# A change to a kernel

A Trainium2 kernel in raw Bass. Each change is traced through the code before it is run; then its result is given, and at the end why.

## The inputs

From the reference program:

~~~python
D_MODEL = 1024
BATCH = 1
SEQ = 256
DEPTH = 2
HEAD_DIM = 64
MEM_DIM = D_MODEL // 4
MEM_HEADS = MEM_DIM // HEAD_DIM
MEM_LEN = 256
FOX_DIM = D_MODEL - MEM_DIM
FOX_HEADS = FOX_DIM // HEAD_DIM
CONV_DIM = D_MODEL - MEM_DIM
CONV_WIDTH = 31
Q_BLOCK = 128
D_FF = ((8 * D_MODEL // 3 + 127) // 128) * 128
N_EXPERTS = 8
TOP_K = 2
EXPERT_FF = 7 * D_MODEL // 2
EXPERT_BLOCK = 128
N_FOX = (DEPTH + 1) // 2
N_CONV = DEPTH // 2
EPS = 1e-6
NEG_INF = -1e30
DEPTH_2 = 1
CHUNK = 64
N_DIFF_HEADS = 4
N_SB_HEADS = 8
DIFF_WIDTH = N_DIFF_HEADS * 2 * HEAD_DIM
SB_WIDTH = N_SB_HEADS * HEAD_DIM
MIX_WIDTH = DIFF_WIDTH + SB_WIDTH
IN_WIDTH = 3 * MIX_WIDTH
D_FF_2 = 4 * D_MODEL
ROPE_THETA = 10000.0
NORM_EPS = 1e-6
N_MOD = 6
_drawn_inputs = setup_inputs
def setup_inputs(seed=0):
    out = dict(first_inputs(seed))
    for name, value in second_inputs(seed + 1).items():
        if name != "x":
            out[name + "_2"] = value
    return out
def setup_inputs(seed=0):
    import zlib
    import numpy as np
    out = dict(_drawn_inputs(seed))
    spreads = {}
    factors = {'norm_mix': 3.631,
     'norm_mem': 8.0,
     'g_mq': 8.0,
     'g_mk': 8.0,
     'fox_g_q': 8.0,
     'fox_g_k': 7.895,
     'conv_b_in': 3.987,
     'conv_dw_b': 3.052,
     'conv_ln_g': 4.541,
     'conv_ln_b': 5.178,
     'ada_b_2': 3.416,
     'mix_norm_g_2': 8.0,
     'lambda_q1_2': 8.0,
     'lambda_k1_2': 8.0,
     'lambda_k2_2': 8.0,
     'diff_subln_g_2': 158.892,
     'ffn_norm_g_2': 18.603,
     'final_norm_g_2': 23.795}
    for name, (base, spread) in spreads.items():
        noise = np.random.default_rng([zlib.crc32(name.encode()), seed]).standard_normal(out[name].shape)
        drawn = base * np.exp(spread * noise) if base else spread * noise
        out[name] = __import__('jax').numpy.asarray(drawn.astype(out[name].dtype))
    for name, factor in factors.items():
        out[name] = (out[name] * factor).astype(out[name].dtype)
    return out
~~~

## The kernel

This version passes the check below. Parts that the changes do not touch are left out, as marked.

~~~python
from contextlib import ExitStack
import numpy as np
import concourse.bass as bass
from concourse import mybir
F32 = mybir.dt.float32
F32R = mybir.dt.float32r
I32 = mybir.dt.int32
U32 = mybir.dt.uint32
ALU = mybir.AluOpType
ACT = mybir.ActivationFunctionType
AX_X = mybir.AxisListType.X
P = 128
D = 1024
KT = D // P
T = 256
TT = T // P
# ... lines 17 to 21 left out
CONV = 768
CT = CONV // P
TAPS = 31
PAD = TAPS - 1
# ... lines 26 to 30 left out
E = 8
EFF = 3584
EFT = EFF // P
CAP = 128
EXTRA = 3
MAXBLK = E + EXTRA
# ... lines 37 to 44 left out
C_ID, C_HEAD, C_ONES = 0, P, 2 * P
C_EPS = 3 * P
C_ROT = C_EPS + 1
# ... lines 48 to 110 left out
def with_modulation(order):
    out, n = [], 0
    for name in order:
        out.append(name)
        if name[0] == "d" and n < ADA_UNITS:
            per = 3 if int(name[1:]) % 3 == 0 else 2
# ... lines 117 to 126 left out
UNITS = UNITS_A + UNITS_B
NUMBER = {name: n for n, name in enumerate(UNITS)}
SPLIT = [name for name in UNITS if not name.startswith("ada")]
POS = {name: p for p, name in enumerate(SPLIT)}
QK_UNITS = ["mk0", "mq0", "fq0", "fq1", "fq2", "fk0", "fk1", "fk2", "mk1", "mq1"]
U0 = len(UNITS_A)
POS0 = len([name for name in UNITS_A if name in POS])
# ... lines 134 to 140 stand in the diff
        self.fills, self.drains, self.at = [0] * 8, [0] * 8, {}
    def add(self, name, bank, own_signal=False, own_drain=False):
        assert name not in self.at, name
        self.at[name] = (bank, self.fills[bank] + 1, self.drains[bank])
        if not own_drain:
            self.drains[bank] += 1
        if not own_signal:
            self.fills[bank] += 1
def build(nc, x_dram, mem_dram, c_dram, cst_dram, cols_dram, main_dram, moe_dram, out):
    ctx = ExitStack()
    with ctx:
        def sb(name, shape, dt=F32):
            return ctx.enter_context(nc.sbuf_tensor(name, shape, dt))
        sems = {}
        def sem(name):
            if name not in sems:
                sems[name] = ctx.enter_context(nc.semaphore(name))
            return sems[name]
# ... lines 159 to 165 left out
        hT = sb("hT", [P, KT, T])
        big = sb("big", [P, 8192])
# ... lines 168 to 176 left out
        nmx = sb("nmx", [P, 3, TT])
        ssum = sb("ssum", [P, 3, TT])
        rsum = sb("rsum", [P, 3, TT])
        gq8 = sb("gq8", [P, 3])
        mod = sb("mod", [P, 48])
        gs = sb("gs", [P, 2, KT])
        lam = sb("lam", [P, 8])
        mx8 = sb("mx8", [P, TT, 8])
        ix8 = sb("ix8", [P, TT, 8], U32)
        lg = sb("lg", [P, TT, E])
# ... lines 187 to 192 stand in the diff
        pexp = sb("pexp", [P, 32])
        etab = sb("etab", [1, 16], I32)
        nbt = sb("nbt", [1, 2], I32)
        warm_out = sb("warm_out", [P, 12])
        def cc(at, n=P):
            return cst[:, at:at + n]
        ident, headones, ones, rot = cc(C_ID), cc(C_HEAD), cc(C_ONES), cc(C_ROT)
# ... lines 200 to 202 left out
        def view(at, a, b, base=None):
            return (big if base is None else base)[:, at:at + a * b].rearrange("p (a b) -> p a b", a=a)
# ... lines 205 to 207 left out
        mem0 = view(0, KT, T)
        x_sq = big[:, 6144:8192]
        upad = view(0, CT, PAD + T)
        cacc = view(1792, CT, T)
        abuf = view(3328, CT, T)
        mem1 = view(3328, KT, T)
        q1 = view(4864, 2, T)
        mkz1 = view(5376, MEM_HEADS, T)
        mv1 = view(6400, TT, MEM)
        c_row = big[:, 6400:6400 + D]
# ... lines 218 to 223 stand in the diff
        scat_b = big[:, 5632:5632 + T]
        sb_l = view(2048, 4, 3 * P)
        normed = view(0, KT, T, sqz)
        selh = sqz[:, 0:FOX_HEADS * P].rearrange("p (h m) -> p h m", h=FOX_HEADS)
        negc = sqz[:, FOX_HEADS * P:FOX_HEADS * P + T]
        xgh = flat(xh)[:, 0:KT * CAP].rearrange("p (a b) -> p a b", a=KT)
        xgl = flat(xl)[:, 0:KT * CAP].rearrange("p (a b) -> p a b", a=KT)
        sg = att_p
        sb_b = view(0, 4, 3 * P, sqz)
# ... lines 233 to 235 left out
        sb_a = att_flat[:, 768:1536].rearrange("p (a b) -> p a b", a=2)
        def pair_of(t, j):
            return t[:, 2 * j:2 * j + 2, :].rearrange("p a b -> p (a b)")
# ... lines 239 to 244 stand in the diff
        S.add("nsum0", 6)
        product("mk0", 0)
# ... lines 247 to 263 left out
        def add_maps(kinds):
            first = len(maps)
# ... lines 266 to 321 left out
        for j in range(4):
            S.add(f"ztok{j}", j)
        S.add("mcum", 5)
        S.add("krow", 4)
        for j in range(2):
            S.add(f"gather{j}", MOE_BANK[f"G{j}"][0], own_drain=True)
# ... lines 328 to 334 stand in the diff
        for j, name in enumerate(WIN):
            product(name, (1 + j) % 4)
# ... lines 337 to 364 left out
        def bank(name):
            return ps[:, S.at[name][0], :]
# ... lines 367 to 370 left out
        def wait_filled(eng, name):
            b, k, _ = S.at[name]
            eng.wait_ge(sem(f"filled{b}"), k)
        def wait_drained(eng, name):
            b, _, k = S.at[name]
            eng.wait_ge(sem(f"drained{b}"), k + 1)
# ... lines 377 to 382 left out
        def wait_done(eng, name, nb=None):
            eng.wait_ge(sem("unit_done"), past_moe(POS[name] + 1, nb))
        def wait_loaded(eng, n, nb=None):
# ... lines 386 to 404 left out
        def _(sp):
            def load(n, nb=None):
                if n >= RAW:
                    before = UNITS[n - RAW]
                    if before not in POS:
                        sp.wait_ge(sem("ada_done"), int(before[3:]) + 1)
                    elif n >= U0 + RAW or n < U0:
                        sp.wait_ge(sem("lo_ready"), past_moe(POS[before] + 1, nb))
                    else:
                        sp.wait_ge(sem("lo_ready"), past_moe(POS0 + n - U0 - RAW + 1, nb))
                src = main_dram[n:n + 1, :, :].rearrange("a p f -> p (a f)")
                sp.dma_start(raw[:, n % RAW, :], src).then_inc(sem(f"ring_loaded{n % RAW}"), 16)
            def load_expert(j, e):
                s = (U0 + j) % RAW
                src = moe_dram[e, j:j + 1, :, :].rearrange("a b p f -> p (a b f)")
                sp.dma_start(raw[:, s, :], src).then_inc(sem(f"ring_loaded{s}"), 16)
            load(0)
            sp.dma_start(flat(mem0), mem_dram).then_inc(sem("ld_mem"), 16)
            sp.dma_start(cst[:, 0:C_ROT], cst_dram[:, 0:C_ROT]).then_inc(sem("ld_cst"), 16)
            sp.dma_start(cols[:, :], cols_dram).then_inc(sem("ld_cols"), 16)
# ... lines 425 to 435 stand in the diff
            with sp.Fori(0, last) as i:
                e = sp.value_load(etab[0:1, bass.ds(i + 1, 1)], min_val=0, max_val=E - 1)
# ... lines 438 to 443 stand in the diff
                k = KT // 2 * half
                wait_raw(sp, "final", k + KT // 2 - 1)
                sp.dma_start(out[:, T * k:T * (k + KT // 2)],
                             sqz[:, T * k:T * (k + KT // 2)]).then_inc(sem("stored"), 16)
            sp.wait_ge(sem("stored"), 32)
        @block.gpsimd
        def _(pool):
            def zero_keys(keys, name):
                pool.memset(keys[:, :, :], 0.0).then_inc(sem(name), 1)
            def subtract_hi(name, src=normed):
                for k in range(POOL_TILES[name]):
                    wait_hi(pool, name, k)
                    pool.tensor_tensor(xl[:, k, :], src[:, k, :], xh[:, k, :].bitcast(F32),
                                       ALU.subtract).then_inc(sem("norm_lo_pool"), 1)
# ... lines 458 to 463 left out
            def normalise(rng):
                for a in rng:
                    w0, w1 = (P, 3 * P) if maps[a]["kind"] != "mem" else (T, 2 * T)
# ... lines 467 to 471 left out
            normalise(fox_maps)
            pool.wait_ge(sem("att_pv"), len(fox_maps))
# ... lines 474 to 480 stand in the diff
                pool.tensor_tensor(al[:, c % 2, :], sg[:, c % 2, :], ah[:, c % 2, :].bitcast(F32),
                                   ALU.subtract).then_inc(sem("hid_lo"), 1)
# ... lines 483 to 485 left out
                if name == f"u{FF0_CH - 1}":
                    subtract_hi("mem1")
# ... lines 488 to 495 stand in the diff
            normalise(diff_maps)
            sbm = cc(C_SBM)
# ... lines 498 to 511 left out
        def _(act):
            step = [0]
            def link(ins):
                step[0] += 1
                ins.then_inc(sem("act_step"), 1)
                act.wait_ge(sem("act_step"), step[0])
# ... lines 518 to 534 left out
            def square(src, dst, j):
                act.activation(dst[:, 512 * j:512 * j + 512], pair_of(src, j), ACT.Square).then_inc(sem("norm_sq"), 1)
# ... lines 537 to 747 left out
            for j in range(4):
                wait_filled(act, f"ztok{j}")
                act.activation(z_tok[:, j // 2, 512 * (j % 2):512 * (j % 2) + 512], bank(f"ztok{j}"),
                               ACT.Copy).then_inc(drained(f"ztok{j}"), 1)
            act.wait_ge(sem("gate_diff"), 1)
            act.activation(pexp[:, 0:2], pexp[:, 0:2], ACT.Exp).then_inc(sem("gate_exp"), 1)
            for j in range(2):
                wait_filled(act, f"gather{j}")
                act.activation(four_of(xgh, j), bank(f"gather{j}"), ACT.Copy).then_inc(sem("gather_hi"), 1)
            act.wait_ge(sem("moe_plan"), 2)
            nb = act.value_load(nbt[0:1, 0:1], min_val=E, max_val=MAXBLK)
            with act.Fori(0, nb) as i:
# ... lines 760 to 764 left out
                def turned_hi(c):
                    b, per, use = MOE_BANK[f"T{c}"]
                    act.wait_ge(sem(f"moe_filled{b}"), i * per + use + 1)
                    act.activation(ah[:, c % 2, :], ps[:, b, :], ACT.Copy).then_inc(sem("moe_hid_hi"), 1)
                for j, (kind, c, half) in enumerate(MOE_ORDER):
                    if kind == "g" and half == 1:
                        act.wait_ge(sem("unit_done"), i * MOE_UNITS + POS0 + j + 1)
                        act.activation(sg[:, c % 2, :], ps[:, 2 * (c % 2), :], ACT.Silu).then_inc(sem("moe_silu"), 1)
                    split_next(j)
                    if kind == "g" and half == 1 and c >= 1:
                        turned_hi(c - 1)
                    if (kind, c, half) == ("d", MOE_CH - 2, 1):
                        turned_hi(MOE_CH - 1)
                        for g in range(2):
# ... lines 779 to 784 stand in the diff
            warm(ACT.Sqrt)
            for j in range(4):
                wait_drained(act, f"scat{j}")
                square(hT, sqz, j)
# ... lines 789 to 799 left out
            for j in range(2):
                wait_done(act, f"sq{j}", nb)
                act.activation(pair_of(qT, 2 + j), bank(f"sq{j}"), ACT.Copy, scale=SCALE).then_inc(drained(f"sq{j}"), 1)
# ... lines 803 to 820 left out
            for j in range(2):
                for g in range(2):
                    wait_drained(act, f"pv{diff_maps[0] // 2 + 2 * j + g}")
                act.activation(att_pT[:, j, :], pair_of(qT, j), ACT.Square).then_inc(sem("sub_sq"), 1)
# ... lines 825 to 867 left out
        def _(pe):
            mm = nc.tensor.matmul
# ... lines 870 to 891 left out
            def head_sum(k):
                pe.wait_ge(sem("qk_sq"), k + 1)
                claim(pe, f"qsum{k}")
                mm(bank(f"qsum{k}"), headones, att_pT[:, k % 2, :], start=True, stop=True).then_inc(filled(f"qsum{k}"), 1)
# ... lines 896 to 925 left out
            def down(name, acc, c, last, count, nb=None):
# ... lines 927 to 930 left out
                pe.wait_ge(sem("hid_lo"), count)
# ... lines 932 to 944 left out
            mm(bank("lam")[:, 0:2], ones, lam[:, 0:2], start=True, stop=True).then_inc(filled("lam"), 1)
# ... lines 946 to 970 left out
            def attention(rng, meanwhile=None):
                n, a0 = len(rng), rng[0]
                for i in range(n + PV_LAG):
# ... lines 974 to 991 left out
                    if 0 <= i - PV_LAG < n:
# ... lines 993 to 1000 left out
                        last = m["kind"] != "diff" or a % 2 == 1
                        mm(o[:, 0:T], m["v"][0], pT[:, 0:T], start=not second, stop=False, skip_group_check=True)
                        if m["kind"] == "mem":
                            ins = mm(o[:, 0:T], m["v"][1], pT[:, T:2 * T], start=False, stop=last,
                                     skip_group_check=True)
                        else:
                            ins = mm(o[:, P:T], m["v"][1], pT[:, T:T + P], start=False, stop=last,
                                     skip_group_check=True)
# ... lines 1009 to 1052 left out
            for c in range(CT):
                if c < CT_PE:
                    wait_drained(pe, f"conv{c}")
                else:
                    pe.wait_ge(sem("conv_tap"), DVE_TAPS - CT + c + 1)
# ... lines 1058 to 1066 left out
            for j in range(4):
                by_channels(f"co{j}", ready=(lambda k: pe.wait_ge(sem("conv_lo"), min(k + 1, CT))) if j == 0 else None)
# ... lines 1069 to 1079 left out
            mm(b[:, 0:E], tri, M[0], start=True, stop=True)
            mm(b[:, E:2 * E], ones, M[0], start=True, stop=False)
            mm(b[:, E:2 * E], tri, M[1], start=False, stop=True)
            mm(b[:, 2 * E:3 * E], ones, M[0], start=True, stop=False)
            mm(b[:, 2 * E:3 * E], ones, M[1], start=False, stop=True).then_inc(filled("mcum"), 1)
            by_token(3)
            def as_rows(name, src):
                claim(pe, name)
                for a in range(2):
                    for t in range(TT):
# ... lines 1090 to 1097 stand in the diff
                        ins = mm(psum[:, CAP * c:CAP * c + CAP], z_tok[:, t, P * (4 * j + c):P * (4 * j + c) + P],
                                 sel[:, t, :], start=(t == 0), stop=(t == TT - 1))
                return ins
            for j in range(4):
                wait_drained(pe, f"ztok{j}")
            pe.wait_ge(sem("moe_sel"), TT)
# ... lines 1104 to 1117 stand in the diff
            with pe.Fori(0, nb) as i:
                def unit(j, k):
                    p = POS0 + j
                    pe.wait_ge(sem("lo_ready"), i * MOE_UNITS + p + 1)
                    return [w[:, p % SPL, :].rearrange("p (k n) -> p k n", k=k) for w in (wh, wl)]
                def spare(use):
                    b, per, at = MOE_BANK[use]
                    pe.wait_ge(sem(f"moe_drained{b}"), i * per + at + 1)
                    return ps[:, b, :], sem(f"moe_filled{b}")
                def spare_drained(use):
                    b, per, at = MOE_BANK[use]
                    pe.wait_ge(sem(f"moe_drained{b}"), i * per + at + 2)
                def turned(c):
                    pe.wait_ge(sem("moe_prod"), i * MOE_CH + c + 1)
                    psum, done = spare(f"T{c}")
# ... lines 1133 to 1141 stand in the diff
                        pe.wait_ge(sem(f"moe_drained{b}"), i * len(MOE_USES[b]) + 1)
                    if kind in "gu":
                        b = 2 * (c % 2) + (kind == "u")
                        w = unit(j, 4)
                        for k in range(4):
                            x = [t[:, 4 * half + k, :] for t in (xgh, xgl)]
                            ins = exact(ps[:, b, :], x, (w[0][:, k, :], w[1][:, k, :]), half == 0 and k == 0,
                                        half == 1 and k == 3)
                    else:
                        w = unit(j, 2)
                        if half == 0:
                            spare_drained(f"T{c}")
                            if c == 0:
                                pe.wait_ge(sem("moe_y"), i * 2 + 1)
                                for b in (4, 5):
                                    pe.wait_ge(sem(f"drained{b}"), before_moe[b])
                        for k in range(2):
                            s = slice(P * (2 * half + k), P * (2 * half + k) + P)
                            for o in range(2):
                                n = slice(512 * o, 512 * o + 512)
                                ins = exact(ps[:, 4 + o, :], (ah[:, c % 2, s], al[:, c % 2, s]),
                                            (w[0][:, k, n], w[1][:, k, n]), c == 0 and half == 0 and k == 0,
                                            c == MOE_CH - 1 and half == 1 and k == 1)
# ... lines 1165 to 1187 stand in the diff
                if name[1] == "v":
                    by_tokens(name, nb)
                else:
                    by_channels(name, nb, arriving("mix2") if j == 0 else None)
                if 1 <= j <= 4:
                    wait_drained(pe, ROPED[j - 1])
                    claim(pe, f"rot{j - 1}")
                    mm(bank(f"rot{j - 1}"), rot, att_pT[:, (j - 1) % 2, :], start=True,
# ... lines 1196 to 1200 left out
            def sb_scores(i):
# ... lines 1202 to 1204 left out
                mm(s[:, T:T + P], k[:, P:T], q[:, P:T], start=True, stop=True).then_inc(filled(f"sbs{i}"), 1)
            for i in (*pair(0), *pair(1)):
                sb_scores(i)
            for j in range(2):
                pe.wait_ge(sem("sub_sq"), j + 1)
                claim(pe, f"sub{j}")
                mm(bank(f"sub{j}"), ones, att_pT[:, j, :], start=True, stop=True).then_inc(filled(f"sub{j}"), 1)
            for g in range(SB_PAIRS + 1):
                for i in pair(g):
# ... lines 1214 to 1218 left out
                    mm(x[:, T:T + P], sufx, m[:, T:T + P], start=True, stop=True,
                       skip_group_check=True).then_inc(filled(f"sbx{i}"), 1)
                for i in pair(g + 2):
                    sb_scores(i)
                for i in pair(g - 1):
# ... lines 1224 to 1229 left out
                    mm(o[:, P:T], v[1], sb_a[:, i % 2, T:T + P], start=False, stop=True,
                       skip_group_check=True).then_inc(sem("sb_pv"), 1)
# ... lines 1232 to 1245 left out
        def _(dve):
            V = nc.vector
            step = [0]
            def link(ins):
                step[0] += 1
                ins.then_inc(sem("dve_step"), 1)
                dve.wait_ge(sem("dve_step"), step[0])
            def stt(out_, in0, scalar, in1, op0, op1):
                return V.scalar_tensor_tensor(out=out_, in0=in0, scalar=scalar, in1=in1, op0=op0, op1=op1)
# ... lines 1255 to 1285 left out
            def norm_shifted(name, gain, scale, at):
                for k in range(KT + 2):
# ... lines 1288 to 1290 left out
                    if k >= 2:
                        t = k - 2
                        wait_hi(dve, name, t)
                        stt(xl[:, t, :], normed[:, t, :], mod[:, at + t:at + t + 1], xh[:, t, :].bitcast(F32), ALU.add,
                            ALU.subtract).then_inc(sem("norm_lo_dve"), 1)
# ... lines 1296 to 1336 left out
            stt(lsf[:, 0, :, :], lsf[:, 0, :, :], 0.0, lsf[:, 1, :, :], ALU.min,
                ALU.subtract).then_inc(sem("fox_logf"), 1)
            split_after("mq0")
            for j in range(6):
                split_after(UNITS_A[3 + j])
                if j == 0:
                    qk_scale("mq0", [(qT[:, 6:8, :], 0, P, gq8[:, 1:2])])
                    wait_lo(dve, "x")
                    V.tensor_copy(selh, ident[:, 0:FOX_HEADS].unsqueeze(2).broadcast_to([P, FOX_HEADS, P])).then_inc(
# ... lines 1346 to 1406 left out
            def residual(name, j):
                h2 = pair_of(hT, j)
                V.tensor_tensor(h2, h2, bank(name), ALU.add).then_inc(drained(name), 1)
# ... lines 1410 to 1419 left out
            def modulation(j):
# ... lines 1421 to 1425 left out
                for o in range(2):
                    ins = V.scalar_tensor_tensor(out=w[:, o, :], in0=w[:, o, :], scalar=1.0, in1=c_row, op0=ALU.mult,
# ... lines 1428 to 1451 left out
            stt(gs[:, 0, :], mod[:, 8:16], 1.0, gains(V_MIX2), ALU.add, ALU.mult)
            stt(gs[:, 1, :], mod[:, 32:40], 1.0, gains(V_FFN2), ALU.add, ALU.mult).then_inc(sem("gs_ready"), 1)
            wait_drained(dve, "lam")
            link(V.tensor_tensor(lam[:, 5:6], lam[:, 3:4], lam[:, 2:3], ALU.subtract))
            link(V.tensor_scalar(lam[:, 6:7], lam[:, 5:6], LAMBDA_INIT, None, ALU.subtract))
            link(V.tensor_scalar(lam[:, 7:8], col(V_SUB), 1.0 - LAMBDA_INIT, None, ALU.mult))
            split_after("mk1")
            norm_lo("mix1")
            split_after("mv1")
            dve.wait_ge(sem("keys1_zeroed"), 1)
# ... lines 1462 to 1467 stand in the diff
                    V.tensor_tensor(upad[:, 2 * j - 6:2 * j - 4, PAD:PAD + T], abuf[:, 2 * j - 6:2 * j - 4, :],
                                    cacc[:, 2 * j - 6:2 * j - 4, :], ALU.mult).then_inc(sem("glu"), 1)
# ... lines 1470 to 1473 left out
            def convolve(first, last):
                for n in range(first, last):
                    tap, c = n // (CT - CT_PE), CT_PE + n % (CT - CT_PE)
# ... lines 1477 to 1480 left out
                    else:
                        dve.wait_ge(sem("conv_tap"), n - (CT - CT_PE) + 1)
# ... lines 1483 to 1493 left out
            for c in range(CT):
                V.tensor_tensor(cacc[:, c, :], cacc[:, c, :], rn[:, :], ALU.subtract).then_inc(sem("ln_centred"), 1)
# ... lines 1496 to 1524 left out
            marks = plan_f[:, 0, :]
            V.tensor_tensor(marks, oh[:, 0, :, :].rearrange("p a b -> p (a b)"),
                            oh[:, 1, :, :].rearrange("p a b -> p (a b)"), ALU.add).then_inc(sem("moe_marks"), 1)
            V.tensor_tensor(pexp[:, 0:2].unsqueeze(2), mx8[:, :, 1:2], mx8[:, :, 0:1],
                            ALU.subtract).then_inc(sem("gate_diff"), 1)
# ... lines 1530 to 1533 left out
            V.tensor_copy(plan_f[:, 2, 0:E], bank("mcum")[:, 2 * E:3 * E]).then_inc(drained("mcum"), 1)
# ... lines 1535 to 1547 left out
            link(V.tensor_tensor(two(9), two(8), plan_f[:, 7, 0:E].unsqueeze(1).broadcast_to([P, TT, E]), ALU.mult))
            link(V.tensor_tensor(plan_f[:, 10, :], plan_f[:, 9, :], pos, ALU.add))
            link(V.tensor_scalar(plan_f[:, 11, 0:E], ei, float(CAP), None, ALU.mult))
            link(V.tensor_tensor(two(12), two(10), plan_f[:, 11, 0:E].unsqueeze(1).broadcast_to([P, TT, E]), ALU.add))
            for a in range(2):
                r = plan_f[:, 13 + a, :].rearrange("p (a b) -> p a b", a=TT)
                link(V.tensor_tensor(r, oh[:, a, :, :], two(12), ALU.mult))
                ins = V.tensor_reduce(kcol[:, a, :], r, AX_X, ALU.add)
                if a == 0:
# ... lines 1557 to 1579 stand in the diff
            link(V.tensor_scalar(pexp[0:1, 16:16 + EXTRA], pexp[0:1, 16:16 + EXTRA], float(E - 1), None, ALU.min))
            V.tensor_copy(etab[0:1, 0:E], cst[0:1, C_EI:C_EI + E])
            V.tensor_copy(etab[0:1, E:E + EXTRA], pexp[0:1, 16:16 + EXTRA]).then_inc(sem("moe_plan"), 1)
            V.tensor_copy(nbt[0:1, 0:1], pexp[0:1, 8:9])
            V.tensor_scalar(nbt[0:1, 1:2], pexp[0:1, 8:9], -1.0, None, ALU.add).then_inc(sem("moe_plan"), 1)
            dve.wait_ge(sem("gate_exp"), 1)
            link(V.tensor_scalar(pexp[:, 2:4], pexp[:, 0:2], 1.0, None, ALU.add))
# ... lines 1587 to 1592 stand in the diff
                dve.wait_ge(sem("gather_hi"), j + 1)
                rest(four_of(xgl, j), bank(f"gather{j}"),
                     four_of(xgh, j)).then_inc(sem(f"moe_drained{MOE_BANK[f'G{j}'][0]}"), 1)
            wait_filled(dve, "grow")
            V.tensor_copy(krow[:, 2:4, :].rearrange("p a b -> p (a b)"), bank("grow")).then_inc(drained("grow"), 1)
# ... lines 1598 to 1604 stand in the diff
                def split_next(j):
                    n, p = U0 + j + SPL, POS0 + j + SPL
                    dve.wait_ge(sem("hi_ready"), i * MOE_UNITS + p + 1)
                    rest(wl[:, p % SPL, :], raw[:, n % RAW, :], wh[:, p % SPL, :]).then_inc(sem("lo_ready"), 1)
                def turned_lo(c):
# ... lines 1610 to 1620 stand in the diff
                        dve.wait_ge(sem("moe_silu"), i * MOE_CH + c + 1)
                        V.tensor_tensor(sg[:, c % 2, :], sg[:, c % 2, :], ps[:, 2 * (c % 2) + 1, :],
                                        ALU.mult).then_inc(sem("moe_prod"), 1)
# ... lines 1624 to 1642 stand in the diff
                            b = MOE_BANK[f"G{g}"][0]
                            dve.wait_ge(sem("gather_hi"), i * 2 + 2 + g + 1)
                            rest(four_of(xgl, g), ps[:, b, :], four_of(xgh, g)).then_inc(sem(f"moe_drained{b}"), 1)
            for j in range(4):
                wait_filled(dve, f"scat{j}")
                residual(f"scat{j}", j)
# ... lines 1649 to 1697 left out
            for g in range(SB_PAIRS):
# ... lines 1699 to 1704 left out
                for i in pair(g):
                    if i >= 4:
                        dve.wait_ge(sem("sb_exp"), i - 3)
                    stt(sb_b[:, i % 4, :], bank(f"sbs{i}")[:, 0:3 * P], 0.0, sb_l[:, i % 4, :], ALU.min,
                        ALU.subtract).then_inc(drained(f"sbs{i}"), 1)
# ... lines 1710 to 1712 left out
                stt(qT[:, g, :], qT[:, g, :], lam[:, 7:8], r, ALU.mult, ALU.mult).then_inc(sem("sub_out"), 1)
                for i in pair(g):
                    wait_filled(dve, f"sbx{i}")
                    wait_drained(dve, f"sbs{i}")
                    V.tensor_tensor(sb_b[:, i % 4, :], sb_b[:, i % 4, :], bank(f"sbx{i}")[:, 0:3 * P],
                                    ALU.subtract).then_inc(drained(f"sbx{i}"), 1)
# ... lines 1719 to 1764 left out
def main_units(A):
    fox, kv, win = A["fox_w_in"][0], A["w_mem_kv"], A["w_in_2"][0]
    by_name = {}
    def put(prefixes, units):
        per = len(units) // len(prefixes)
# ... lines 1770 to 1792 left out
    for j, (kind, c, half) in enumerate(MOE_ORDER):
# ... lines 1794 to 1806 left out
    for at, name in ((V_MIX, "norm_mix"), (V_MEM, "norm_mem"), (V_FFN, "norm_ffn"), (V_CB, "conv_b_in"),
                     (V_DWB, "conv_dw_b"), (V_LNG, "conv_ln_g"), (V_LNB, "conv_ln_b"), (V_MIX2, "mix_norm_g_2"),
                     (V_FFN2, "ffn_norm_g_2"), (V_FIN2, "final_norm_g_2"), (V_SUB, "diff_subln_g_2"),
                     (V_ADA, "ada_b_2"), (V_TAP, "conv_dw")):
        put(at, A[name])
    for at, name in ((V_FGQ, "fox_g_q"), (V_FGK, "fox_g_k"), (V_GMQ, "g_mq"), (V_GMK, "g_mk")):
# ... lines 1813 to 1832 left out
        drams.append(nc.dram_tensor(name, a.shape, F32, kind="ExternalInput").ap())
# ... lines 1834 to 1838 left out
~~~

## The check

Each version is built for the chip and then run in the instruction-level simulator with its race detector on. The run must end, and the outputs must be finite and agree with the reference within bounds. A version can fail by a data race, a semaphore race, a deadlock, NaN or inf, wrong values, a read of memory that it has not written, or a refusal by the build. The simulator fills memory that was never written with NaN and refuses most reads of bytes that still belong to an earlier tile.

## Change 1, to the kernel above

~~~diff
--- before.py
+++ after.py
@@ -134,7 +134,7 @@
 MOE_ORDER = [(name[0], int(name[1:]), half) for name in ffn_order(MOE_CH, ("g", "u"), "d") for half in range(2)]
 MOE_UNITS = len(MOE_ORDER)
 assert MOE_UNITS % RAW == 0 and MOE_UNITS % SPL == 0
-MOE_USES = {6: ["T0", "S2", "T2", "T4", "T6", "G1"], 7: ["S0", "S1", "T1", "S3", "T3", "T5", "G0"]}
+MOE_USES = {6: ["T0", "T2", "T4", "T6", "G1"], 7: ["T1", "T3", "T5", "G0"]}
 MOE_BANK = {use: (b, len(uses), j) for b, uses in MOE_USES.items() for j, use in enumerate(uses)}
 class Sessions:
     def __init__(self):
@@ -187,6 +187,11 @@
         ixf = sb("ixf", [P, TT, 2])
         oh = sb("oh", [P, 2, TT, E])
         plan_f = sb("plan_f", [P, 16, 16])
+        kidx = sb("kidx", [P, 2, TT], U32)
+        yidx = sb("yidx", [P, 2, TT], U32)
+        kept = sb("kept", [P, 2, TT])
+        gkept = sb("gkept", [P, 2, TT])
+        kfl = sb("kfl", [P, 2, TT])
         lt8 = sb("lt8", [P, E, E])
         kcol = sb("kcol", [P, 2, TT])
         gcol = sb("gcol", [P, 2, TT])
@@ -218,6 +223,11 @@
         diag = view(6912, DIAG_RING, P)
         z_tok = view(0, TT, D)
         y_tok = big[:, 2048:3072]
+        x_blk = big[:, 3072:4096]
+        zeros = big[:, 0:D]
+        upad_flat = big[:, 0:CT * (PAD + T)]
+        y_got = [view(0, TT, D), view(5888, TT, D)]
+        y_kept = y_got[0]
         krow = view(4096, 4, T)
         sel = view(5120, TT, CAP)
         scat = big[:, 5376:5376 + T]
@@ -239,6 +249,10 @@
         def four_of(t, j):
             return t[:, 4 * j:4 * j + 4, :].rearrange("p a b -> p (a b)")
         ps = ctx.enter_context(nc.psum_tensor("ps", [P, 8, 512], F32))
+        x_rows = nc.dram_tensor("x_rows", (MAXBLK + 1, P, D), F32).ap()
+        y_rows = nc.dram_tensor("y_rows", (MAXBLK + 1, P, D), F32).ap()
+        x_by_row = x_rows.rearrange("a p f -> (a p) f")
+        y_by_row = y_rows.rearrange("a p f -> (a p) f")
         S = Sessions()
         def product(name, b):
             S.add(name, b, own_signal=True)
@@ -328,7 +342,7 @@
         S.add("grow", 5)
         before_moe = list(S.drains)
         for j in range(4):
-            S.add(f"scat{j}", 4 + j)
+            S.add(f"scat{j}", (6, 7, 4, 5)[j])
         S.add("nsum5", 0)
         ROPED = ("dq0", "dq1", "dk0", "dk1")
         WIN = UNITS_B[:12]
@@ -425,11 +439,18 @@
             sp.dma_start(flat(hT), x_dram).then_inc(sem("ld_x"), 16)
             for n in range(1, U0):
                 load(n)
+                if n == NUMBER["u2"]:
+                    sp.wait_ge(sem("upad_zeroed"), 1)
+                    sp.dma_start(x_rows.rearrange("a p f -> p a f"),
+                                 zeros.unsqueeze(1).broadcast_to([P, MAXBLK + 1, D])).then_inc(sem("x_rows_zeroed"), 16)
                 if n == 2:
                     sp.dma_start(cst[:, C_ROT:C_END], cst_dram[:, C_ROT:C_END]).then_inc(sem("ld_cst_rest"), 16)
             for j in range(MOE_UNITS):
                 sp.wait_ge(sem("lo_ready"), POS0 + j - RAW + 1)
                 load_expert(j, slice(0, 1))
+                if j == 20:
+                    sp.wait_ge(sem("x_scattered"), 16 * 2 * TT)
+                    sp.dma_start(x_blk, x_rows[1:2, :, :].rearrange("a p f -> p (a f)")).then_inc(sem("x_loaded"), 16)
             sp.wait_ge(sem("moe_plan"), 2)
             nb = sp.value_load(nbt[0:1, 0:1], min_val=E, max_val=MAXBLK)
             last = sp.value_load(nbt[0:1, 1:2], min_val=E - 1, max_val=MAXBLK - 1)
@@ -438,6 +459,15 @@
                 for j in range(MOE_UNITS):
                     sp.wait_ge(sem("lo_ready"), i * MOE_UNITS + POS0 + MOE_UNITS + j - RAW + 1)
                     load_expert(j, bass.ds(e, 1))
+                    if j == 12:
+                        sp.wait_ge(sem("moe_y"), i * 2 + 3)
+                        sp.dma_start(y_rows[bass.ds(i, 1), :, :].rearrange("a p f -> p (a f)"),
+                                     y_tok).then_inc(sem("y_stored"), 16)
+                    if j == 20:
+                        b, per, use = MOE_BANK["G1"]
+                        sp.wait_ge(sem(f"moe_filled{b}"), i * per + use + 1)
+                        sp.dma_start(x_blk, x_rows[bass.ds(i + 2, 1), :, :].rearrange("a p f -> p (a f)")).then_inc(
+                            sem("x_loaded"), 16)
             for n in range(U0, len(UNITS)):
                 load(n, nb)
             for half in range(2):
@@ -474,7 +504,7 @@
             pool.dma_start(big[:, 3328:3328 + KT * T], mem_dram).then_inc(sem("ld_mem1"), 16)
             pool.dma_start(c_row, c_dram.broadcast_to([P, D])).then_inc(sem("ld_c"), 16)
             zero_keys(mkz1, "keys1_zeroed")
-            pool.memset(upad[:, :, 0:PAD], 0.0).then_inc(sem("upad_zeroed"), 1)
+            pool.memset(upad_flat, 0.0).then_inc(sem("upad_zeroed"), 1)
             subtract_hi("ffn0")
             def hidden_lo(c, count):
                 pool.wait_ge(sem("hid_hi"), count)
@@ -488,8 +518,37 @@
             subtract_hi("mix1")
             normalise(mem_maps)
             wait_done(pool, "co3")
-            pool.memset(y_tok, 0.0).then_inc(sem("moe_y"), 1)
-            pool.memset(scat, 0.0).then_inc(sem("moe_scat"), 1)
+            pool.memset(y_tok[:, 0:1], 0.0).then_inc(sem("moe_y"), 1)
+            pool.memset(x_blk[:, 0:1], 0.0).then_inc(sem("y_stored"), 1)
+            for j in range(4):
+                wait_drained(pool, f"ztok{j}")
+            pool.wait_ge(sem("x_rows_zeroed"), 16)
+            pool.wait_ge(sem("moe_rows"), 1)
+            for a in range(2):
+                for t in range(TT):
+                    pool.indirect_dma_start(x_by_row, bass.IndirectOffsetOnAxis(kidx[:, a, t:t + 1], 0), z_tok[:, t, :],
+                                            None).then_inc(sem("x_scattered"), 16)
+            pool.wait_ge(sem("moe_plan"), 2)
+            last = pool.value_load(nbt[0:1, 1:2], min_val=E - 1, max_val=MAXBLK - 1)
+            pool.wait_ge(sem("x_scattered"), 16 * 2 * TT)
+            pool.wait_ge(sem("moe_kept"), 2)
+            pool.wait_ge(sem("y_stored"), last * 16 + 1)
+            pool.tensor_tensor(kfl[:, 0, :], kept[:, 0, :], kept[:, 1, :], ALU.add).then_inc(sem("y_all"), 1)
+            pool.wait_ge(sem("y_all"), 1)
+            for t in range(TT):
+                for a in range(2):
+                    pool.indirect_dma_start(y_got[a][:, t, :], None, y_by_row,
+                                            bass.IndirectOffsetOnAxis(yidx[:, a, t:t + 1], 0)).then_inc(
+                                                sem(f"y_got{t}"), 16)
+            for t in range(TT):
+                pool.wait_ge(sem(f"y_got{t}"), 32)
+                pool.tensor_scalar(y_got[0][:, t, :], y_got[0][:, t, :], gkept[:, 0, t:t + 1], None,
+                                   ALU.mult).then_inc(sem("y_gated"), 1)
+                pool.tensor_scalar(y_got[1][:, t, :], y_got[1][:, t, :], gkept[:, 1, t:t + 1], None,
+                                   ALU.mult).then_inc(sem("y_gated"), 1)
+                pool.wait_ge(sem("y_gated"), 2 * t + 2)
+                pool.tensor_tensor(y_kept[:, t, :], y_got[0][:, t, :], y_got[1][:, t, :],
+                                   ALU.add).then_inc(sem("y_kept"), 1)
             for j in range(4):
                 wait_drained(pool, f"scat{j}")
             zero_keys(kz, "keys_zeroed")
@@ -779,6 +838,7 @@
                             b, per, use = MOE_BANK[f"G{g}"]
                             act.wait_ge(sem(f"moe_filled{b}"), i * per + use + 1)
                             act.activation(four_of(xgh, g), ps[:, b, :], ACT.Copy).then_inc(sem("gather_hi"), 1)
+                act.wait_ge(sem("y_stored"), i * 16 + 1)
                 for g in range(2):
                     act.activation(y_tok[:, 512 * g:512 * g + 512], ps[:, 4 + g, :],
                                    ACT.Copy).then_inc(sem("moe_y"), 1)
@@ -1090,8 +1150,6 @@
                         ins = mm(bank(name)[:, T * a + P * t:T * a + P * t + P],
                                  src[:, a, t:t + 1].broadcast_to([P, P]), ident, start=True, stop=True)
                 ins.then_inc(filled(name), 1)
-            pe.wait_ge(sem("moe_keys"), 1)
-            as_rows("krow", kcol)
             def gather(psum, j):
                 for c in range(4):
                     for t in range(TT):
@@ -1104,14 +1162,23 @@
             for j in range(2):
                 claim(pe, f"gather{j}")
                 gather(bank(f"gather{j}"), j).then_inc(filled(f"gather{j}"), 1)
+            as_rows("krow", kcol)
             pe.wait_ge(sem("moe_plan"), 2)
             nb = pe.value_load(nbt[0:1, 0:1], min_val=E, max_val=MAXBLK)
             pe.wait_ge(sem("moe_gates"), 2)
             as_rows("grow", gcol)
+            def tokens_of_earlier_blocks(psum, j):
+                for c in range(2):
+                    o = 2 * j + c
+                    for t in range(TT):
+                        at = T * c + P * t
+                        mm(psum[:, at:at + P], y_kept[:, t, P * o:P * o + P], ident, start=(c == 0 and t == 0), stop=False,
+                           skip_group_check=True)
             def scatter(psum, j):
                 for c in range(2):
                     o = 2 * j + c
-                    ins = mm(psum[:, T * c:T * c + T], y_tok[:, P * o:P * o + P], scat, start=True, stop=True)
+                    ins = mm(psum[:, T * c:T * c + T], y_tok[:, P * o:P * o + P], scat, start=False, stop=True,
+                             skip_group_check=True)
                 return ins
             for b in (0, 1, 2, 3, 6, 7):
                 pe.wait_ge(sem(f"drained{b}"), before_moe[b])
@@ -1133,9 +1200,12 @@
                     for f in range(4):
                         ins = pe.transpose(psum[:, P * f:P * f + P], sg[:, c % 2, P * f:P * f + P], ident)
                     ins.then_inc(done, 1)
-                def scattered(j):
-                    psum, done = spare(f"S{j}")
-                    scatter(psum, j).then_inc(done, 1)
+                def next_rows(g):
+                    psum, done = spare(f"G{g}")
+                    for f in range(4):
+                        at = 512 * g + P * f
+                        ins = pe.transpose(psum[:, P * f:P * f + P], x_blk[:, at:at + P], ident)
+                    ins.then_inc(done, 1)
                 for j, (kind, c, half) in enumerate(MOE_ORDER):
                     if j < 2:
                         b = MOE_BANK[f"G{half}"][0]
@@ -1165,23 +1235,21 @@
                     ins.then_inc(sem("unit_done"), 1)
                     if (kind, half) == ("g", 1) and c >= 1:
                         turned(c - 1)
-                    if (kind, half) == ("u", 1) and c < 4:
-                        if c == 0:
-                            pe.wait_ge(sem("moe_y"), i * 2 + 1)
-                            pe.wait_ge(sem("moe_scat"), i + 1)
-                        scattered(c)
                     if (kind, c, half) == ("d", MOE_CH - 2, 1):
                         turned(MOE_CH - 1)
-                        pe.wait_ge(sem("moe_sel"), i * TT + 2 * TT)
+                        pe.wait_ge(sem("x_loaded"), i * 16 + 16)
                         for g in range(2):
-                            psum, done = spare(f"G{g}")
-                            gather(psum, g).then_inc(done, 1)
-            pe.wait_ge(sem("moe_y"), nb * 2 + 1)
-            pe.wait_ge(sem("moe_scat"), nb + 1)
+                            next_rows(g)
             for b in (6, 7):
                 pe.wait_ge(sem(f"moe_drained{b}"), nb * len(MOE_USES[b]) + 1)
-            for j in range(4):
+            pe.wait_ge(sem("y_kept"), TT)
+            for j in range(4):
+                if j == 2:
+                    pe.wait_ge(sem("moe_y"), nb * 2 + 1)
                 claim(pe, f"scat{j}")
+                tokens_of_earlier_blocks(bank(f"scat{j}"), j)
+            pe.wait_ge(sem("moe_scat"), 1)
+            for j in range(4):
                 scatter(bank(f"scat{j}"), j).then_inc(filled(f"scat{j}"), 1)
             norm_sum(5)
             for j, name in enumerate(WIN):
@@ -1462,6 +1530,7 @@
             keys("mk1", mkz1, 0, col(V_GMK + 1))
             split_after("mq1")
             dve.wait_ge(sem("upad_zeroed"), 1)
+            dve.wait_ge(sem("x_rows_zeroed"), 16)
             for j in range(6):
                 if j >= 3:
                     wait_drained(dve, f"ci{j}")
@@ -1557,23 +1626,17 @@
                     link(ins)
             ins.then_inc(sem("moe_keys"), 1)
             iota = cc(C_IOTA, CAP)
-            def select(count, first=False):
-                if not first:
-                    dve.wait_ge(sem("keys_moved"), count)
-                for t in range(TT):
-                    V.tensor_scalar(sel[:, t, :], iota, kcol[:, 0, t:t + 1], None,
-                                    ALU.is_equal).then_inc(sem("sel_half"), 1)
-                dve.wait_ge(sem("sel_half"), count * TT + TT)
-                for t in range(TT):
-                    stt(sel[:, t, :], iota, kcol[:, 1, t:t + 1], sel[:, t, :], ALU.is_equal,
-                        ALU.add).then_inc(sem("moe_sel"), 1)
-                dve.wait_ge(sem("moe_sel"), count * TT + TT)
-                V.tensor_scalar(kcol[:, :, :], kcol[:, :, :], -float(CAP), None, ALU.add).then_inc(sem("keys_moved"), 1)
             dve.wait_ge(sem("moe_keys"), 1)
-            wait_filled(dve, "krow")
-            select(0, first=True)
-            link(V.tensor_tensor(plan_f[0:1, 15, 0:E], plan_f[0:1, 5, 0:E], plan_f[0:1, 4, 0:E], ALU.add))
-            link(V.tensor_scalar(pexp[0:1, 8:9], plan_f[0:1, 15, E - 1:E], float(E), None, ALU.add))
+            for t in range(TT):
+                V.tensor_scalar(sel[:, t, :], iota, kcol[:, 0, t:t + 1], None,
+                                ALU.is_equal).then_inc(sem("sel_half"), 1)
+            dve.wait_ge(sem("sel_half"), TT)
+            for t in range(TT):
+                stt(sel[:, t, :], iota, kcol[:, 1, t:t + 1], sel[:, t, :], ALU.is_equal,
+                    ALU.add).then_inc(sem("moe_sel"), 1)
+            V.tensor_copy(kidx[:, :, :], kcol[:, :, :]).then_inc(sem("moe_rows"), 1)
+            link(V.tensor_tensor(plan_f[:, 15, 0:E], plan_f[:, 5, 0:E], plan_f[:, 4, 0:E], ALU.add))
+            link(V.tensor_scalar(pexp[:, 8:9], plan_f[:, 15, E - 1:E], float(E), None, ALU.add))
             link(V.tensor_tensor(lt8[0:1, 0:EXTRA, :], plan_f[0:1, 15, 0:E].unsqueeze(1).broadcast_to([1, EXTRA, E]),
                                  cst[0:1, C_XI:C_XI + EXTRA * E].rearrange("p (a b) -> p a b", a=EXTRA), ALU.is_le))
             link(V.tensor_reduce(pexp[0:1, 16:16 + EXTRA], lt8[0:1, 0:EXTRA, :], AX_X, ALU.add))
@@ -1587,6 +1650,11 @@
             V.reciprocal(gcol[:, 0, :], pexp[:, 2:4]).then_inc(sem("moe_gates"), 1)
             dve.wait_ge(sem("moe_gates"), 1)
             V.tensor_tensor(gcol[:, 1, :], gcol[:, 0, :], pexp[:, 0:2], ALU.mult).then_inc(sem("moe_gates"), 1)
+            link(V.tensor_scalar(pexp[:, 9:10], pexp[:, 8:9], -1.0, float(CAP), ALU.add, ALU.mult))
+            link(V.tensor_scalar(kept[:, :, :], kcol[:, :, :], pexp[:, 9:10], None, ALU.is_lt))
+            V.tensor_tensor(gkept[:, :, :], gcol[:, :, :], kept[:, :, :], ALU.mult).then_inc(sem("moe_kept"), 1)
+            link(V.tensor_tensor(kfl[:, :, :], kcol[:, :, :], kept[:, :, :], ALU.mult))
+            V.tensor_copy(yidx[:, :, :], kfl[:, :, :]).then_inc(sem("moe_kept"), 1)
             wait_filled(dve, "krow")
             V.tensor_copy(krow[:, 0:2, :].rearrange("p a b -> p (a b)"), bank("krow")).then_inc(drained("krow"), 1)
             for j in range(2):
@@ -1598,7 +1666,10 @@
             wait_drained(dve, "krow")
             wait_drained(dve, "grow")
             sid = cst[:, C_SID:C_SID + 1]
-            dve.wait_ge(sem("moe_scat"), 1)
+            link(V.tensor_scalar(krow[:, 0:2, :], krow[:, 0:2, :], pexp[:, 9:10], None, ALU.subtract))
+            link(stt(scat, krow[:, 0, :], sid, krow[:, 2, :], ALU.is_equal, ALU.mult))
+            link(stt(scat_b, krow[:, 1, :], sid, krow[:, 3, :], ALU.is_equal, ALU.mult))
+            V.tensor_tensor(scat, scat, scat_b, ALU.add).then_inc(sem("moe_scat"), 1)
             dve.wait_ge(sem("moe_plan"), 2)
             nb = dve.value_load(nbt[0:1, 0:1], min_val=E, max_val=MAXBLK)
             with dve.Fori(0, nb) as i:
@@ -1610,11 +1681,6 @@
                     b = MOE_BANK[f"T{c}"][0]
                     dve.wait_ge(sem("moe_hid_hi"), i * MOE_CH + c + 1)
                     rest(al[:, c % 2, :], ps[:, b, :], ah[:, c % 2, :]).then_inc(sem(f"moe_drained{b}"), 1)
-                def add_tokens(s):
-                    b, per, use = MOE_BANK[f"S{s}"]
-                    dve.wait_ge(sem(f"moe_filled{b}"), i * per + use + 1)
-                    h2 = pair_of(hT, s)
-                    V.tensor_tensor(h2, h2, ps[:, b, :], ALU.add).then_inc(sem(f"moe_drained{b}"), 1)
                 for j, (kind, c, half) in enumerate(MOE_ORDER):
                     if (kind, half) == ("u", 1):
                         dve.wait_ge(sem("unit_done"), i * MOE_UNITS + POS0 + j + 1)
@@ -1624,19 +1690,6 @@
                     split_next(j)
                     if (kind, half) == ("g", 1) and c >= 1:
                         turned_lo(c - 1)
-                    if (kind, half) == ("u", 1) and c < 4:
-                        add_tokens(c)
-                    if (kind, c, half) == ("g", 3, 0):
-                        select(i + 1)
-                    if (kind, c, half) == ("g", 4, 0):
-                        stt(scat, krow[:, 0, :], sid, krow[:, 2, :], ALU.is_equal, ALU.mult).then_inc(sem("scat_half"), 1)
-                        stt(scat_b, krow[:, 1, :], sid, krow[:, 3, :], ALU.is_equal,
-                            ALU.mult).then_inc(sem("scat_half"), 1)
-                        dve.wait_ge(sem("scat_half"), i * 3 + 2)
-                        V.tensor_scalar(krow[:, 0:2, :], krow[:, 0:2, :], -float(CAP), None,
-                                        ALU.add).then_inc(sem("scat_half"), 1)
-                        dve.wait_ge(sem("scat_half"), i * 3 + 3)
-                        V.tensor_tensor(scat, scat, scat_b, ALU.add).then_inc(sem("moe_scat"), 1)
                     if (kind, c, half) == ("d", MOE_CH - 2, 1):
                         turned_lo(MOE_CH - 1)
                         for g in range(2):
~~~

### Trace

1. The hunks in order.
- MOE_USES: bank 6 holds T0, T2, T4, T6, G1 (five uses); bank 7 holds T1, T3, T5, G0 (four).
- New small tiles kidx, yidx, kept, gkept, kfl. New views of `big`: x_blk 3072..4096, zeros 0..1024, upad_flat 0..1716, y_got at 0..2048 and 5888..7936.
- DRAM x_rows and y_rows, 12 blocks of 128 rows. scat sessions use banks 6, 7, 4, 5.
- SP: zeroing of x_rows, loads of x_blk, stores of y_tok.
- Pool: full upad memset, one-column memsets, four scatters, four gathers, gating and sum.
- ACT waits on y_stored. PE: krow moved, S uses removed, transposes of x_blk, final accumulation.
- DVE: wait x_rows_zeroed; select, add_tokens and key moving removed; one scat build, kept and yidx added.

2. x_rows zeroing. Pool writes `pool.memset(upad_flat, 0.0)`, 6 * 286 = 1716 columns, which cover the 1024 of zeros. SP waits `upad_zeroed` >= 1 before the DMA. DVE waits `x_rows_zeroed` >= 16 before the printed glu writes upad. Could SP block at u2 for ever? Pool's memset stands before `subtract_hi("ffn0")`, and SP already loaded every unit up to u2, so earlier phases can finish. mem0 (0..2048) was already overwritten in fragments by the old memset, in its tiles 0 to 5; tile 6 is newly touched, and the lines that would show its last reader are left out.

3. Scatter. kcol is complete after `moe_keys`; `V.tensor_copy(kidx...)` signals `moe_rows`. Pool waits for ztok0..3 drained, x_rows_zeroed and moe_rows. Four indirect DMAs bring x_scattered to 64, and both readers wait for `16 * 2 * TT` = 64, the full total, so no partial fill can satisfy them. Do the four scatters collide? A key is block * 128 + position, unique per assignment, so rows are distinct. The Trainium skill's DMA page asks only for unique indices within one DMA, which holds. The four are unordered with each other; disjoint rows close that unless the accesses are judged by whole tensor.

4. x_blk. Prologue j == 20 loads block 1. Loop trip i loads block i+2 after `moe_filled6 >= 5i + 5`. PE in trip i waits x_loaded >= 16i + 16: trip 0 needs 16 (prologue), trip 1 needs 32 (SP trip 0), trip nb-1 needs 16nb, which is 1 + last loads. The highest index is last - 1 + 2 = nb <= 11, inside 12; that block is still zero. The G1 signal follows both groups of transposes, since the TensorE page has matmuls complete in program order. The next load therefore does not overwrite live x_blk.

5. Does Pool's memset of x_blk[:, 0:1] race with the first SP load? SP waits x_scattered, and the scatters are issued after the memset on Pool, with no direct wait for the memset. Issue order alone is not completion. SWDGE descriptors are built by Q7 cores 0 and 1, which reach the DMA after finishing their own share of the memset; cores 2 to 7 are not thereby covered. Between them stand waits on ztok drains and moe_rows, and SP at j == 20 also needs lo_ready of MoE unit 20 - RAW. These give time, and `d0` adds a wait on moe_y, but moe_y belongs to the preceding memset. This is a residual doubt, not a certain fault.

6. Banks 6 and 7. The initial gather's drain leaves both at 1. In bank 6, trip 0 needs T0 >= 1, T2 >= 2, T4 >= 3, T6 >= 4, G1 >= 5; the G1 drain gives 6, and trip 1 starts at 5 + 1. In bank 7, T1, T3, T5, G0 need 1, 2, 3, 4, and the next trip needs 5. The exit wait is nb * 5 + 1 and nb * 4 + 1. Use order matches issue order: T5 and T6 precede G0 and G1. The transpose output has x_blk feature column 512g + 128f on partitions and slots in columns, which is the layout of four_of(xgh, g). Both psum and input are F32.

7. y_tok. ACT trip i waits y_stored >= 16i + 1. Trip 0 is met by the memset's 1. SP's store i waits moe_y >= 2i + 3, the value after ACT's two writes of trip i (1 + 2(i+1)). ACT trip 1 needs 17, one full store. Stores never overlap, because store i+1 needs ACT's next writes, so an early engine increment cannot stand in for another DMA. The y_tok memset precedes them: PE at `d0` waits moe_y >= 1. The last block is not stored; Pool waits last * 16 + 1. SP reaches j == 12 of the next block's loads after all loads of block i, so no cycle appears.

8. DVE planning. pexp[:, 8:9] now covers all partitions and needs plan_f rows 4 and 5 there. Their writers are left out; plan_f[:, 7, 0:E] is used on all partitions. pexp 9 is (nb - 1) * 128. Could gkept read gcol[:, 1] unfinished? Two linked DVE instructions follow the gcol write, each waited for. kept, kfl and yidx are each linked. Rejected keys become 0, a stored finite row, multiplied by 0.

9. krow. PE dropped `wait_ge(moe_keys, 1)`, but waits moe_sel >= TT, whose producers follow DVE's wait on moe_keys. kcol is no longer changed. DVE waits for krow only after moe_plan and both moe_gates increments, and PE's gathers need nothing DVE does after that point, so there is no cycle. scat subtracts (nb - 1) * 128, then compares with sid; scat at 5376 overlaps old mkz1, whose PE reads precede the krow matmul that DVE waited for.

10. Gathers. y_got[0] overwrites z_tok; PE's initial gather and the scatters ended before blocks were stored. y_got[1] ends at 7936 < 8192 and starts where scat_b ends (5888). y_got{t} is waited at 32, the total of its two DMAs. y_gated values 2 and 4 precede each add. kfl is rewritten by Pool only after moe_kept = 2, after yidx read it.

11. Final PSUM. Banks 6 and 7 are free by moe_drained, 4 and 5 by `moe_y >= nb * 2 + 1`, tested before scat2. The first matmul has start=True for c = 0, t = 0 only; by the PSUM page it clears the bits over the whole bank and all four quadrants. The other three groups of 128 columns find clear bits and overwrite, then scatter adds with start=False. Columns T*c + P*t match the pair layout of hT. Every assignment is in exactly one path: kept rows by y_kept, last-block rows by scat.

12. Weighing. No certain fault appears. The remaining doubts are step 5's one-column memset, step 3's unordered scatters, and left-out writers of plan_f rows and early users of big. The riskiest new access is the SP reload of x_blk under PE's transposes, closed by `sp.wait_ge(sem(f"moe_filled{b}"), i * per + use + 1)`. The forecast is a pass, with a data race as the next likeliest outcome.

Verdict before the run: it passes the check (chance of passing: 75 in 100).

### Result

The version failed with a data race.

~~~text
RaceCondition: Single-core race (core 0)
WRITE(big) without proper synchronization with prior op WRITE(big) which is Pool instruction #92, but this WRITE is only synchronized with Pool instructions through #91. The current op is SDMA packets on HWDGE queue of SP (qSPDynamicHW) engines 0,1,2,3,4,5,6,7,8,9,10,11,12,13,14,15 (#113 on engine 0).
Prior Instruction I-1063 :  PL Memset out=[dt.float32@big_set+3072:[[8192, 128], [1, 1]]] mode=Const constant=0  update:S[y_stored]++1
Current Instruction I-268 :  SP DMACopy wait:S[x_scattered]>=64 out=[dt.float32@big_set+3072:[[8192, 128], [1, 1024]]] in=[dt.float32@x_rows_set+131072:[[1024, 128], [1, 1024]]] queue=qSPDynamicHW mode=Copy oob_is_err=True cce_op=AluOpType.bypass single_packet=False ant_dge_precooked=True  update:S[x_loaded]+=16
  Fil
~~~

## Trying a fix

Step 5 of the trace found it. Pool #92, I-1063, is `pool.memset(x_blk[:, 0:1], 0.0)`, signalling `y_stored`; SP's I-268, the `j == 20` load, waits only for `x_scattered` >= 64 and is covered through Pool #91. The message is cut after "Fil".

~~~diff
--- before.py
+++ after.py
@@ -450,4 +450,5 @@
                 load_expert(j, slice(0, 1))
                 if j == 20:
+                    sp.wait_ge(sem("y_stored"), 1)
                     sp.wait_ge(sem("x_scattered"), 16 * 2 * TT)
                     sp.dma_start(x_blk, x_rows[1:2, :, :].rearrange("a p f -> p (a f)")).then_inc(sem("x_loaded"), 16)
~~~

The memset's own increment is the only one `y_stored` can have before SP's loop, so a wait for 1 covers exactly Pool #92. Pool issues that memset before the scatters that SP already awaits, so no cycle appears. No count, tile or address changes. The remaining risk is a fault later in the run that this stop hid, in the block reloads, the indirect gathers or the final accumulation; their printed waits recount correctly, so a pass is likely. Chance of passing: 79 in 100.

The patched version passed the check.

The passing run confirms that the missing order was the wait on `y_stored`, and that no other fault stopped this version in the simulator; the patched version was not run on a chip. The patch cures the fault. By the same reasoning a Pool wait for `y_stored` >= 1 before those scatters would also order the pair; that was not run.

## Why change 1 failed

The deciding rule is on the Trainium skill's GPSIMD page: a Pool instruction's completion gates whatever waits on its semaphore, and does not hold back the next Pool instruction. The scatters behind the memset raise `x_scattered`, and Pool issues them without first waiting for `y_stored`.

Before the change there was no `x_blk`, and the memset at this place cleared `scat` and raised `moe_scat`, for which DVE waited before it rewrote `scat`.

By the page alone, a Q7 core late with its share could zero feature column 0 of block 1 after the load. The page allows that, but four completed scatters and several waits lie between, so actual harm is not run and unclear.

The trace in hindsight. Step 5 found the exact pair and then let it go. Its words "These give time, and `d0` adds a wait on moe_y, but moe_y belongs to the preceding memset" name the missing order, yet it closed as "a residual doubt, not a certain fault". Elapsed time was taken as a substitute for a semaphore.

The printed code settled it. In the failing version the waiters on `y_stored` are ACT at the end of a trip and Pool much later, behind `last * 16 + 1`. Nothing leads from either to SP's load at `j == 20`. Step 5 itself says "Issue order alone is not completion".

Step 12 repeats the error. It calls the in-loop reload of `x_blk` the riskiest access, although step 4 had closed that one, and keeps the open first load as a mere doubt.

Step 3's other doubt, the four scatters unordered with each other, is also in the patched version, which ran without a report. Writes to distinct rows need no order between them; that the keys are distinct rests in part on lines that are left out.

Step 8 is wrong in one detail. It says that kept, kfl and yidx are each linked, but the copy to `yidx` only raises `moe_kept`. That does no harm, since Pool waits for `moe_kept` >= 2 before it uses `yidx`.

To carry over. When a Pool memset is added only to carry a semaphore increment, check who else writes the bytes it touches. Each such writer that comes after the memset needs a chain of waits that starts from the completion of the memset or of a later Pool compute instruction, or from an explicit drain behind it. A semaphore raised by a later Pool DMA does not provide one unless a wait that covers the memset or an explicit drain on Pool came before it issued that DMA.
